# A change to a kernel

A Trainium2 kernel in Tile. Each change is traced through the code before it is run; then its result is given, and at the end why.

## The inputs

From the reference program:

~~~python
D_MODEL = 2048
BATCH = 1
SEQ = 512
DEPTH = 1
HEAD_DIM = 128
N_HEADS_TOTAL = D_MODEL // HEAD_DIM
N_HEADS_A = N_HEADS_TOTAL // 2
N_HEADS_B = N_HEADS_TOTAL - N_HEADS_A
DIFF_QK_DIM = HEAD_DIM // 2
WIDTH_A = N_HEADS_A * HEAD_DIM
WIDTH_B = N_HEADS_B * HEAD_DIM
MIX_WIDTH = WIDTH_A + WIDTH_B
IN_PROJ_WIDTH = 3 * WIDTH_A + 3 * WIDTH_B
DILATED_PATTERNS = ((128, 1), (512, 4), (2048, 16))
D_FF = -(-8 * D_MODEL // (3 * 256)) * 256
ROPE_THETA = 10000.0
RMS_EPS = 1e-6
Q_BLOCK = 128
kernel_name = "hymba_dilated_diffattn_swiglu_block"
_drawn_inputs = setup_inputs
def setup_inputs(seed: int = 0) -> dict:
    key = jax.random.key(seed)
    ks = jax.random.split(key, 20)
    f32 = jnp.float32
    def nrm(k, shape, scale):
        return jax.random.normal(k, shape, f32) * scale
    def gain(k):
        return 1.0 + nrm(k, (DEPTH, D_MODEL), 0.05)
    x = jax.random.normal(ks[0], (BATCH, SEQ, D_MODEL), f32)
    c = jax.random.normal(ks[1], (BATCH, D_MODEL), f32)
    offset = jax.random.randint(ks[2], (BATCH, 1), 0, 4096, dtype=jnp.int32)
    positions = offset + jnp.arange(SEQ, dtype=jnp.int32)[None, :]
    return {
        "x": x,
        "c": c,
        "positions": positions,
        "w_ada": nrm(ks[3], (DEPTH, D_MODEL, 6 * D_MODEL), 0.5 * D_MODEL ** -0.5),
        "b_ada": nrm(ks[4], (DEPTH, 6 * D_MODEL), 0.02),
        "g_pre_attn": gain(ks[5]),
        "w_in": nrm(ks[6], (DEPTH, D_MODEL, IN_PROJ_WIDTH), D_MODEL ** -0.5),
        "g_out_a": 1.0 + nrm(ks[7], (DEPTH, HEAD_DIM), 0.05),
        "lambda_q1": nrm(ks[8], (DEPTH, DIFF_QK_DIM), 0.1),
        "lambda_k1": nrm(ks[9], (DEPTH, DIFF_QK_DIM), 0.1),
        "lambda_q2": nrm(ks[10], (DEPTH, DIFF_QK_DIM), 0.1),
        "lambda_k2": nrm(ks[11], (DEPTH, DIFF_QK_DIM), 0.1),
        "g_subln_b": 1.0 + nrm(ks[12], (DEPTH, HEAD_DIM), 0.05),
        "w_out": nrm(ks[13], (DEPTH, MIX_WIDTH, D_MODEL), MIX_WIDTH ** -0.5),
        "g_post_attn": gain(ks[14]),
        "g_pre_ffn": gain(ks[15]),
        "w_gate": nrm(ks[16], (DEPTH, D_MODEL, D_FF), D_MODEL ** -0.5),
        "w_up": nrm(ks[17], (DEPTH, D_MODEL, D_FF), D_MODEL ** -0.5),
        "w_down": nrm(ks[18], (DEPTH, D_FF, D_MODEL), D_FF ** -0.5),
        "g_post_ffn": gain(ks[19]),
    }
def setup_inputs(seed=0):
    import zlib
    import numpy as np
    out = dict(_drawn_inputs(seed))
    spreads = {}
    factors = {'g_pre_attn': 4.086,
     'g_out_a': 4.675,
     'lambda_q1': 5.218,
     'lambda_k1': 53.05,
     'lambda_q2': 64.0,
     'g_subln_b': 6.436,
     'g_post_attn': 3.52,
     'g_pre_ffn': 2.808,
     'g_post_ffn': 4.0,
     'lambda_k2': 8.0}
    for name, (base, spread) in spreads.items():
        noise = np.random.default_rng([zlib.crc32(name.encode()), seed]).standard_normal(out[name].shape)
        drawn = base * np.exp(spread * noise) if base else spread * noise
        out[name] = __import__('jax').numpy.asarray(drawn.astype(out[name].dtype))
    for name, factor in factors.items():
        out[name] = (out[name] * factor).astype(out[name].dtype)
    return out
~~~

## The kernel

This version passes the check below. Parts that the changes do not touch are left out, as marked.

~~~python
import math
import concourse.bass as bass
from concourse import mybir
F = mybir.dt.float32
R = mybir.dt.float32r
I32 = mybir.dt.int32
AF = mybir.ActivationFunctionType
OP = mybir.AluOpType
S, D, DFF = 512, 2048, 5632
KC = D // 128
EPS = 1e-6
SCALE_A = 128 ** -0.5
# ... lines 13 to 28 left out
def body(tc, t):
# ... lines 30 to 33 left out
    with ctx:
        cp = ctx.enter_context(tc.tile_pool(name="consts", bufs=1))
        up = ctx.enter_context(tc.tile_pool(name="units", bufs=1))
        wp = ctx.enter_context(tc.tile_pool(name="weights", bufs=3))
        sp = ctx.enter_context(tc.tile_pool(name="small", bufs=8))
        dp = ctx.enter_context(tc.tile_pool(name="spill", bufs=1, space=bass.MemoryType.DRAM))
        pp = ctx.enter_context(tc.tile_pool(name="psum", bufs=1, space=bass.MemoryType.PSUM))
        ctx.enter_context(tc.manual_schedule())
        def U(tag, shape, dt=F, name=None):
            return up.tile(shape, dt, tag=tag, name=name or tag)
        def PS(b, shape=(128, 512)):
            return pp.tile(list(shape), F, tag=f"b{b}", name=f"b{b}")
        cst = cp.tile([128, 310], F, name="cst")
        ident, col, colg, c_in = cst[:, 0:128], cst[:, 128:288], cst[:, 288:294], cst[:, 294:310]
# ... lines 48 to 52 left out
        tabs = U("T0", [128, 4, 512], name="tabs")
# ... lines 54 to 231 left out
        def mm_x(ps, whi, wlo, ahi, alo, start, stop, **kw):
            pe.matmul(ps, ahi, whi, start=start, stop=False, **kw)
            pe.matmul(ps, ahi, wlo, start=False, stop=False, **kw)
            pe.matmul(ps, alo, whi, start=False, stop=stop, **kw)
# ... lines 236 to 251 left out
        steps = []
        def add(kind, src, mm, **kw):
            steps.append(dict(kind=kind, src=src, mm=mm, **kw))
            return len(steps) - 1
        from collections import defaultdict
        start_ev = defaultdict(list)
        pe_ev = defaultdict(list)
        mid_ev = defaultdict(list)
        post_ev = defaultdict(list)
        aux = defaultdict(list)
# ... lines 262 to 266 left out
        bank = {}
        V = {}
        QK = {}
        def proj_group_w(kcs, banks, key, korder=range(KC)):
# ... lines 271 to 274 left out
                def mm(hi, lo, half, j=j):
                    if j == 0 and half == 0:
                        for b in range(n):
                            bank[key, b] = PS(banks[b])
                    hi4 = hi.rearrange("p (k c) -> p k c", k=kcs)
                    lo4 = lo.rearrange("p (k c) -> p k c", k=kcs)
                    work = [(b, k) for b in range(n) for k in range(kcs)]
                    h = len(work) // 2
                    for b, k in (work[:h] if half == 0 else work[h:]):
                        kc = korder[j * kcs + k]
                        c = slice(128 * b, 128 * b + 128)
                        mm_w(bank[key, b], hi4[:, k, c], lo4[:, k, c], *hh(kc),
                             j == 0 and k == 0, j == ntile - 1 and k == kcs - 1)
# ... lines 288 to 292 left out
                def mm(hi, lo, half, j=j):
                    hi4 = hi.rearrange("p (k c) -> p k c", k=2)
                    lo4 = lo.rearrange("p (k c) -> p k c", k=2)
                    for tb in (0, 1) if half == 0 else (2, 3):
                        if j == 0:
                            bank[key, tb] = PS(banks[tb])
                        for k in range(2):
                            kc = 2 * j + k
                            mm_x(bank[key, tb], hi4[:, k, :], lo4[:, k, :],
                                 *hh(kc, slice(128 * tb, 128 * tb + 128)), kc == 0, kc == KC - 1)
# ... lines 303 to 307 left out
                def mm(hi, lo, half, j=j):
                    kc = KORDER2[j]
                    if j == 0 and half == 0:
                        for b in range(8):
                            bank[key, b] = PS(b)
                    if half == 0:
                        for tb in range(4):
                            mm_x(bank[key, tb], hi[:, 0:512], lo[:, 0:512], *hh(kc, slice(128 * tb, 128 * tb + 128)),
                                 j == 0, j == KC - 1)
                    else:
                        for b in range(4):
                            c = slice(512 + 128 * b, 640 + 128 * b)
                            mm_w(bank[key, 4 + b], hi[:, c], lo[:, c], *hh(kc), j == 0, j == KC - 1)
# ... lines 321 to 370 left out
        units = []
# ... lines 372 to 504 left out
        def place_unit(n, kind, head, qbs, hn, s):
            s0, s0b, s1, s1b, s2 = unit_stages(n, kind, head, qbs)
# ... lines 507 to 551 left out
        post_late = defaultdict(list)
# ... lines 553 to 555 left out
        post_end = defaultdict(list)
# ... lines 557 to 642 left out
        for part in range(2):
# ... lines 644 to 685 left out
        def a_head(h):
            bk = [0, 1] if h % 2 == 0 else [2, 3]
# ... lines 688 to 701 left out
        LR = ["R4", "R5", "R8", "R9", "R6", "R7", "R10", "R11"]
        KP_ORDER = [4, 5, 6, 7, 0, 1, 2, 3]
        def mix_split(hf, kc):
# ... lines 705 to 709 left out
            hi, lo = mixhl[hf, kc // 8][:, kc % 8, :], mixhl[hf, 2 + kc // 8][:, kc % 8, :]
# ... lines 711 to 713 left out
        for hf in range(2):
            for r in range(2):
                for jj, kp in enumerate(KP_ORDER):
                    for cl in range(2):
                        cg = 2 * r + cl
                        def mm(hi, lo, half, hf=hf, r=r, jj=jj, kp=kp, cl=cl):
                            hi4 = hi.rearrange("p (k c) -> p k c", k=2)
                            lo4 = lo.rearrange("p (k c) -> p k c", k=2)
                            tb = half
                            if jj == 0:
                                bank["wo", hf, r, cl, tb] = PS(4 * r + 2 * cl + tb)
                            for k in range(2):
                                kc = 2 * kp + k
                                ts_ = slice(128 * tb, 128 * tb + 128)
                                mm_x(bank["wo", hf, r, cl, tb], hi4[:, k, :], lo4[:, k, :],
                                     mixhl[hf, kc // 8][:, kc % 8, ts_], mixhl[hf, 2 + kc // 8][:, kc % 8, ts_],
                                     jj == 0 and k == 0, jj == 7 and k == 1)
# ... lines 731 to 733 left out
        for jj, kp in enumerate(KP_ORDER):
            for k in range(2):
                kc = 2 * kp + k
                s = wsteps[0, 0, jj, 0]
                post_ev[(W0 - 3, W0 - 2, W0 - 1, W0)[jj] if jj < 4 else s - 4].append(lambda kc=kc: mix_split(0, kc))
                post_ev[wsteps[0, 1, jj, 0]].append(lambda kc=kc: mix_split(1, kc))
        SA = {}
        def sa(name, j, tb, lo):
            if name[0] == "E":
# ... lines 743 to 749 stand in the diff
            for gu in range(2):
                for kh in range(2):
                    for j in range(4):
                        def mm(hi, lo, half, hf=hf, gu=gu, kh=kh, j=j):
                            hi4 = hi.rearrange("p (k c) -> p k c", k=2)
                            lo4 = lo.rearrange("p (k c) -> p k c", k=2)
                            tb = half
                            if kh == 0 and j == 0:
                                bank["f0", hf, gu, tb] = PS(2 * gu + tb)
                            for k in range(2):
                                a = f"A{hf + 1}{kh + 1}"
                                mm_x(bank["f0", hf, gu, tb], hi4[:, k, :], lo4[:, k, :],
                                     sa(a, 2 * j + k, tb, 0), sa(a, 2 * j + k, tb, 1),
                                     kh == 0 and j == 0 and k == 0, kh == 1 and j == 3 and k == 1)
                        add("w", wgu[0, 2 * gu + kh, j], mm)
        F1 = len(steps)
        SLOTS = [("m1", "A11", "X"), ("P", "E1", "Y"), ("Q", "E2", "X"), ("Y2", "E4", "Y"), ("R", "E3", "X"),
                 ("m2", "A12", "W"), ("T", "A22", "X")]
        rawt, USE = {}, {}
        def s_bank(g, kind):
            return {"X": (0, 1) if g % 2 else (2, 3), "Y": (4, 5), "W": (6, 7)}[kind]
        for g in range(1, 11):
            for name, a, bk in SLOTS:
                for j in range(4):
                    def mm(hi, lo, half, g=g, name=name, a=a, bk=bk, j=j):
                        hi4 = hi.rearrange("p (k c) -> p k c", k=2)
                        lo4 = lo.rearrange("p (k c) -> p k c", k=2)
                        tb = half
                        first = name in ("m1", "P", "m2") and j == 0
                        if first:
                            bank["s", g, bk, tb] = PS(s_bank(g, bk)[tb])
                        for k in range(2):
                            mm_x(bank["s", g, bk, tb], hi4[:, k, :], lo4[:, k, :],
                                 sa(a, 2 * j + k, tb, 0), sa(a, 2 * j + k, tb, 1),
# ... lines 784 to 822 stand in the diff
        def ada_use(n, ch, half):
            def go(raw):
                ada_dot(raw, half, red[:, 2 + n, half, ch:ch + 1])
            return go
        silud = dp.tile([128, 2048], F, name="silud")
# ... lines 828 to 835 left out
        rowd = dp.tile([2, 16, 128], F, name="rowd")
        def ada_row(n, b):
            which = n - 2
            r = red[:, 2 + n, 0, :]
            def go_dve():
                dve.tensor_tensor(r, r, red[:, 2 + n, 1, :], op=OP.add)
                dve.tensor_tensor(r, r, cslice(6 + 2 * which), op=OP.add)
                dve.tensor_tensor(r, r, cslice(7 + 2 * which), op=OP.mult)
# ... lines 844 to 854 stand in the diff
            return go_dve, go_pe, load
        for i in range(W0, W0 + NW):
            dve_cost[i] += 0.6
        for i, c in dve_late.items():
            dve_cost[i] += c
        todo = [(hn, k, h, qbs) for hn, (k, h) in enumerate(order)
                for qbs in (((0,), (1,), (2,), (3,)) if k == "B" else ((0, 1), (2,), (3,)))]
        ada_todo = [(n, ch, hf) for n in (2, 0, 1) for ch in range(16) for hf in range(2)]
# ... lines 863 to 880 left out
        for i in range(W0 + 60):
# ... lines 882 to 905 left out
            while ada_todo and i < W0 + 46 and i >= 1 and t_dve + 1.14 <= t_end + (M_ADA if i < W0 else M_ADAW) and \
                    t_dma + 1.45 <= t_end + M_DMA and len(aux[i]) < NAUX:
                t_dma += 1.45
                n, ch, hf = ada_todo.pop(0)
# ... lines 910 to 915 left out
                elif n == 2 and ch == 15 and hf:
                    row = ada_row(2, 6)
                    post_end[i].append(row[0])
                    mid_ev[i + 2].insert(0, row[1])
                    rows_todo.append(row[2])
            if rows_todo and scored is not None and i > scored:
                start_ev[i].append(rows_todo.pop())
            t_pe = t_end
        for h in range(4, 8):
            place_late(h, h + 8, W0 + 1 + (h - 4))
        assert not todo and not rq and not rows_todo, (len(todo), len(rq))
        assert not ada_todo
# ... lines 928 to 943 stand in the diff
        XU = {0: "P1", 1: "P4", 2: "P1", 3: "P4"}
        def wo_alloc(hf):
            for tb in (2 * hf, 2 * hf + 1):
                HF["u", tb] = U(UU[tb], [128, 2048], name=f"u{tb}")
                HF["ss", tb] = sp.tile([128, 8], F, name="wss", tag="wss", bufs=4)
        def wo_xload(hf):
            for tb in (2 * hf, 2 * hf + 1):
                HF["x", tb] = U(XU[tb], [128, 2048], name=f"x{tb}")
                sync.dma_start(HF["x", tb], xtok[tb])
        def wo_evac(hf, r, cl, tl_):
            tb = 2 * hf + tl_
            cg = 2 * r + cl
            ps = bank["wo", hf, r, cl, tl_]
# ... lines 957 to 959 left out
        def rstd(ss, n):
            if n > 1:
                dve.reduce_sum(ss[:, 5:6], ss[:, 0:n], axis=mybir.AxisListType.X)
                src = ss[:, 5:6]
            else:
                src = ss[:, 0:1]
            dve.tensor_scalar(ss[:, 6:7], src, 1.0 / D, EPS, op0=OP.mult, op1=OP.add)
            pool.tensor_tensor(ss[:, 7:8], ss[:, 6:7], mhalf[:, 0:1], op=OP.pow)
# ... lines 968 to 983 left out
        def h2_tr(hf, i, b):
            st = {}
            def go_pe():
# ... lines 987 to 992 left out
            def go_v():
                ps = st["p"]
# ... lines 995 to 1002 left out
                for k in range(2):
                    a = f"A{hf + 1}{k + 1}"
                    hi, lo = SA[a, 0][:, i, :], SA[a, 1][:, i, :]
# ... lines 1006 to 1009 left out
        class Pieces:
            def __init__(self):
                self.free = []
            def add(self, *pieces):
                self.free += pieces
            def get(self, only=None):
                for n, p in enumerate(self.free):
                    if only is None or p[0] in only:
                        return self.free.pop(n)
                return None
        stage, rawp = Pieces(), Pieces()
        def cut(tag, name, n=2):
            v = U(tag, [128, n, 1024], name=name)
            return [(tag, v[:, k, :]) for k in range(n)]
        def v3(p, a):
            return p[1].rearrange("p (a c) -> p a c", a=a)
        esum = {}
        def e_load(j):
            if j < 8:
                p = stage.get()
                sync.dma_start(v3(p, 4), h2d[j])
                esum[j] = p
        def e_sums(j):
            h, e = v3(esum[j], 4), stage.get()
            o = v3(e, 4)
            dve.tensor_tensor(o[:, 0, :], h[:, 2, :], h[:, 3, :], op=OP.subtract)
            dve.tensor_tensor(o[:, 1, :], o[:, 0, :], h[:, 0, :], op=OP.subtract)
            dve.tensor_tensor(o[:, 2, :], h[:, 0, :], h[:, 2, :], op=OP.subtract)
# ... lines 1038 to 1071 stand in the diff
            for tb in range(2):
                g, dst = bank["f0", hf, 0, tb], v3(p, 2)[:, tb, :]
                act.activation(dst, g, AF.Sigmoid)
                dve.tensor_tensor(dst, dst, g, op=OP.mult)
        def f0_up(hf):
            for tb in range(2):
                dst = v3(ffn["f0", hf], 2)[:, tb, :]
                dve.tensor_tensor(dst, dst, bank["f0", hf, 1, tb], op=OP.mult)
        def s_copy(g, what, bk):
            p = ffn[g, what] = stage.get()
# ... lines 1082 to 1097 left out
        def s_act2a(g):
            tmp = ffn[g, "c21"] = stage.get()
            for tb in range(2):
                act.activation(v3(tmp, 2)[:, tb, :], bank["s", g, "X", tb], AF.Sigmoid)
                dve.tensor_tensor(v3(tmp, 2)[:, tb, :], v3(tmp, 2)[:, tb, :], bank["s", g, "X", tb], op=OP.mult)
        def s_act2b(g):
            tmp, y = ffn[g, "c21"][1], ffn.pop((g, "y1"))
            dve.tensor_tensor(tmp, tmp, y[1], op=OP.mult)
            stage.add(y)
        def stage_alloc(n):
            if n == 0:
                stage.add(*cut("P6", "stage6"))
                sb = U("SB", [128, 1024], name="stageb")
# ... lines 1111 to 1131 stand in the diff
            at(4).append(lambda g=g: s_copy(g, "s1", "X"))
            at(8).append(lambda g=g: s_copy(g, "y1", "Y"))
            at(12).append(lambda g=g: s_copy(g, "u2", "X"))
            at(16).append(lambda g=g: s_comb(g, "u2", "Y", OP.subtract))
            at(20).append(lambda g=g: s_copy(g, "u3", "X"))
            at(21).append(lambda g=g: s_c22(g))
            at(24).append(lambda g=g: s_comb(g, "s1", "W", OP.add))
            at(25).append(lambda g=g: s_act1(g))
# ... lines 1140 to 1162 stand in the diff
                wloads.pop(0)
                rawp_of[g, n, j] = p
                rawt[g, n, j] = p[1]
                sync.dma_start(p[1], wgu[g, q, j])
        def w_sums(e):
            for g in range(1, 11):
                k = e - F1 - 28 * (g - 1)
                for j in range(4):
                    if k - j == -4:
# ... lines 1172 to 1179 stand in the diff
            p = e + 2
# ... lines 1181 to 1202 stand in the diff
            post_ev[w1 + 1 + i // 2].append(lambda cl=cl, tl_=tl_: wo_evac(0, 0, cl, tl_))
        start_ev[w1 + 4].append(lambda: wo_xload(0))
        b1 = wsteps[1, 0, 0, 0]
        for i, (cl, tl_) in enumerate([(0, 0), (0, 1), (1, 0), (1, 1)]):
            post_ev[b1 + i // 2].append(lambda cl=cl, tl_=tl_: wo_evac(0, 1, cl, tl_))
        post_ev[b1 + 2].append(lambda: [rstd(HF["ss", tb], 4) for tb in (0, 1)])
        post_ev[b1 + 3].append(lambda: wo_res(0))
        post_ev[b1 + 4].append(lambda: wo_res(1))
        post_ev[b1 + 5].append(lambda: rstd(HF["ss", 0], 1))
        post_ev[b1 + 6].append(lambda: (wo_norm(0), rstd(HF["ss", 1], 1)))
# ... lines 1213 to 1220 left out
        for i, (cl, tl_) in enumerate([(0, 0), (0, 1), (1, 0), (1, 1)]):
# ... lines 1222 to 1224 left out
        for i, (cl, tl_) in enumerate([(0, 0), (0, 1), (1, 0), (1, 1)]):
            post_ev[b1].append(lambda cl=cl, tl_=tl_: wo_evac(1, 1, cl, tl_))
        post_ev[b1 + 1].append(lambda: [rstd(HF["ss", tb], 4) for tb in (2, 3)])
        post_ev[b1 + 2].append(lambda: wo_res(2))
        post_ev[b1 + 3].append(lambda: (wo_res(3), rstd(HF["ss", 2], 1)))
        post_ev[b1 + 4].append(lambda: (wo_norm(2), rstd(HF["ss", 3], 1)))
        post_ev[b1 + 5].append(lambda: (wo_norm(3), h2_alloc(1)))
        for i in range(8):
            a, b = h2_tr(1, i, 4 + i % 4)
# ... lines 1234 to 1258 stand in the diff
            queue.append(("w", i))
            for j in range(len(aux[i])):
                queue.append(("a", i, j))
        cons = []
        for i in range(-LA, NSTEP):
            if i + LA < NSTEP and i + LA >= 0 and steps[i + LA]["src"] is not None:
                cons.append(("w", i + LA))
            if i >= 0:
                for j in range(len(aux[i])):
                    cons.append(("a", i, j))
        raws = {}
# ... lines 1270 to 1282 stand in the diff
                sync.dma_start(w, src)
                raws[it] = w
                ptr[0] += 1
        def take(it):
            assert cons[used[0]] == it, (cons[used[0]], it)
            used[0] += 1
            return raws.pop(it)
        hl = {}
        def do_hi(i):
            if i < NSTEP:
                raw = take(("w", i)) if steps[i]["src"] is not None else steps[i]["prov"]()
                hi = wp.tile([128, 1024], R, name="w_hi", tag="hi", bufs=3)
# ... lines 1295 to 1298 left out
        def do_lo(i):
            if i < NSTEP:
                raw, hi = hl[i]
                lo = wp.tile([128, 1024], R, name="w_lo", tag="lo", bufs=3)
# ... lines 1303 to 1348 left out
                p1_load_ada(s + 3)
                p1_load_w(s + 3)
        pump_loads()
        for i in range(4):
            late_load(i)
# ... lines 1354 to 1360 stand in the diff
            early = W0 <= i < W0 + 16
            if early:
                do_hi(i + LA)
                do_lo(i + LA)
            for _, f in sorted(pe_ev[i], key=lambda z: z[0]):
# ... lines 1366 to 1368 left out
            s = steps[i]
# ... lines 1370 to 1388 left out
            for j, (src, f) in enumerate(aux[i]):
                f(take(("a", i, j)))
                pump_loads()
            w_free(i)
            w_sums(i)
# ... lines 1394 to 1421 stand in the diff
    A = lambda n: np.asarray(inp[n])
    con = np.ascontiguousarray
    arr = {}
    x = A("x")[0]
    arr["xtok"] = con(x.reshape(4, 128, 2048))
    arr["positions"] = con(A("positions").reshape(1, 512))
    arr["lam"] = con(np.concatenate([A("lambda_q1"), A("lambda_k1"), A("lambda_q2"), A("lambda_k2")], 0))
    wa = A("w_ada")[0]
    ba = A("b_ada")[0]
# ... lines 1431 to 1464 left out
    tiles = []
# ... lines 1466 to 1482 left out
    vgrp(2048 + 512)
    arr["win"] = con(np.concatenate(tiles, 0))
    arr["wout"] = con(A("w_out")[0].reshape(8, 2, 128, 4, 512).transpose(3, 0, 2, 1, 4)).reshape(4, 8, 128, 1024)
    gu = np.empty((11, 2, 2, 4, 128, 2, 512), f32)
# ... lines 1487 to 1493 stand in the diff
    import concourse.bacc as bacc
    import concourse.tile as tile
    from concourse.bass_utils import run_bass_kernel_spmd
    nc = bacc.Bacc("TRN2", target_bir_lowering=False, num_devices=1)
# ... lines 1498 to 1507 left out
~~~

## The check

Each version is built for the chip and then run in the instruction-level simulator with its race detector on. The run must end, and the outputs must be finite and agree with the reference within bounds. A version can fail by a data race, a semaphore race, a deadlock, NaN or inf, wrong values, a read of memory that it has not written, or a refusal by the build. The simulator fills memory that was never written with NaN and refuses most reads of bytes that still belong to an earlier tile. Tile gives a tile its slot at its first write; tiles of one tag take their slots in the order in which the code first writes them, while other ready work may be reordered; a deadlock over slots is found when the kernel is built. The race detector takes semaphore waits and drains, with what follows from them, as order. Queue order serves between TensorE's matmuls and transposes, except in the row-tile case below; on another engine it does not order a compute instruction's write after an earlier compute instruction's read, whatever the distance. It also counts as data races, when nothing orders them, two engines on one PSUM bank and 32-partition quadrant, reads included; two matmuls from different row tiles of one tiling mode into one bank and quadrant; and two Pool instructions in which different Q7 cores both read or both write the same 16 partitions, the cores being counted from each operand's start partition. A wait on an engine's compute instruction covers its earlier compute instructions. Most reads of SBUF or PSUM bytes last written under another tensor's name are refused, padding included.

## Change 1, to the kernel above

~~~diff
--- before.py
+++ after.py
@@ -743,7 +743,8 @@
                 e = SA[name[0], lo, j // 2]
                 return e[:, j % 2, int(name[1]) - 1, 128 * tb:128 * tb + 128]
             return SA[name, lo][:, j, 128 * tb:128 * tb + 128]
-        act2d = dp.tile([22, 128, 2, 512], F, name="act2d")
+        ACOMBO = {"A11": 0, "A12": 1, "A22": 2, "E1": 3, "E3": 4, "E2": 5, "E4": 6}
+        acts = dp.tile([7, 11, 128, 2, 2, 256], F, name="acts")
         wgu = t["wgu"]
         F0 = len(steps)
         for hf in range(2):
@@ -784,39 +785,43 @@
                                  first and k == 0, j == 3 and k == 1, skip_group_check=True)
                     add("s", None, mm, prov=lambda g=g, name=name, j=j: rawt[g, USE[name], j])
         D0 = len(steps)
-        wd = t["wdown"]
-        acthl, actf = {}, {}
-        def act_load(n):
-            if n < 88:
-                u = actu[n // 2 % 2][:, n % 2, :, :]
-                sync.dma_start(u, act2d[n % 22])
-                actf[n] = u
-        for cg in range(4):
-            for jj in range(22):
-                def mm(hi, lo, half, cg=cg, jj=jj):
-                    if jj == 0 and half == 0:
-                        for tb in range(4):
-                            bank["d", cg, tb] = PS(4 * (cg % 2) + tb)
-                    hi4 = hi.rearrange("p (k c) -> p k c", k=2)
-                    lo4 = lo.rearrange("p (k c) -> p k c", k=2)
-                    ahi, alo = acthl[cg, jj]
-                    for tb in (2 * half, 2 * half + 1) if half in (0, 1) else (half - 2,):
-                        for k in range(2):
-                            ts_ = slice(128 * tb, 128 * tb + 128)
-                            mm_x(bank["d", cg, tb], hi4[:, k, :], lo4[:, k, :], ahi[:, k, ts_], alo[:, k, ts_],
-                                 jj == 0 and k == 0, jj == 21 and k == 1)
-                def prep(part, cg=cg, jj=jj):
-                    src = actf[22 * cg + jj]
-                    if part == 0:
-                        hl_ = U(("R6", "R7", "R10")[(22 * cg + jj) % 3], [128, 4, 512], R, name="acthl")
-                        ahi, alo = hl_[:, 0:2, :], hl_[:, 2:4, :]
-                        act.activation(ahi, src, AF.Copy)
-                        acthl[cg, jj] = (ahi, alo)
-                    else:
-                        ahi, alo = acthl[cg, jj]
-                        dve.tensor_tensor(alo, src, ahi.bitcast(F), op=OP.subtract)
-                        act_load(22 * cg + jj + 3)
-                add("w", wd[cg, jj], mm, prep=prep)
+        wds = t["wds"]
+        DB = {"X": (0, 1), "Y": (4, 5), "Z": (2, 3), "W": (6, 7)}
+        DP = {"m1": ("A11", "X"), "P": ("E1", "Y"), "R": ("E3", "Z"), "Y2": ("E4", "W"),
+              "Q": ("E2", "X"), "m2": ("A12", "Y"), "T": ("A22", "Z")}
+        DUSE = {"m1": "C", "P": "C", "Q": "C", "T": "C", "R": "B12", "Y2": "B22", "m2": "B21"}
+        dseq, dpos = [], {}
+        for c in range(2):
+            seq = []
+            if c == 0:
+                seq += [("m1", 0), ("m1", 1), ("P", 0), ("m1", 2), ("P", 1), ("R", 0), ("Y2", 0), ("R", 1), ("Y2", 1)]
+            else:
+                seq += [("m1", 0), ("m1", 1), ("P", 0), ("R", 0), ("Y2", 0), ("m1", 2), ("P", 1), ("R", 1), ("Y2", 1)]
+            for j in range(2, 11):
+                seq += [("m1", j + 1)] * (j < 10) + [("P", j), ("R", j), ("Y2", j)]
+            for j in range(11):
+                seq += [("Q", j), ("m2", j)]
+            seq += [("T", j) for j in range(11)]
+            for name, j in seq:
+                dpos[c, name, j] = D0 + len(dseq)
+                dseq.append((c, name, j))
+        atile, draw = {}, {}
+        for c, name, j in dseq:
+            def mm(hi, lo, half, c=c, name=name, j=j):
+                a, bk = DP[name]
+                hi4 = hi.rearrange("p (k c) -> p k c", k=2)
+                lo4 = lo.rearrange("p (k c) -> p k c", k=2)
+                at = atile[c, name, j]
+                tb = half
+                first = j == 0 and name not in ("Q", "T")
+                if first:
+                    bank["d", c, name, tb] = PS(DB[bk][tb])
+                ps = bank["d", c, {"Q": "m1", "T": "R"}.get(name, name), tb]
+                for k in range(2):
+                    ts_ = slice(128 * tb, 128 * tb + 128)
+                    mm_x(ps, hi4[:, k, :], lo4[:, k, :], at[:, 0, k, ts_], at[:, 1, k, ts_],
+                         first and k == 0, j == 10 and k == 1, skip_group_check=True)
+            add("d", None, mm, prov=lambda c=c, name=name, j=j: draw[c, DUSE[name], j])
         NSTEP = len(steps)
         adar = t["adar"]
         GTG = {}
@@ -844,11 +849,11 @@
             def go_pe():
                 ps = PS(b, (128, 128))
                 pe.transpose(ps[0:16, :], r, ident)
-                row = tabs[0:16, 3, 0:128] if n == 2 else U("P3", [16, 128], name="row")
+                row = tabs[0:16, 3, 0:128] if n == 2 else U("R1", [16, 128], name="row")
                 act.activation(row, ps[0:16, :], AF.Copy)
                 act.dma_start(rowd[which], row)
             def load():
-                GTG[which] = U("P2" if which == 0 else "R11", [128, 4, 512], name=f"gtg{which}")
+                GTG[which] = U("P2" if which == 0 else "R5", [128, 4, 512], name=f"gtg{which}")
                 src = rowd[which]
                 act.dma_start(GTG[which].rearrange("p a n -> p (a n)"), bass.AP(
                     tensor=src.tensor, offset=src.offset, ap=[[0, 128], [1, 2048]]))
@@ -928,16 +933,21 @@
         ada_todo = [(3, ch, hf) for ch in range(16) for hf in range(2)]
         start_ev[W0 + 50].append(lambda: [act.dma_start(silud[:, 1024 * h:1024 * h + 1024], silu_h[h]) for h in range(2)])
         def silu_back():
-            v = U("P0", [128, 2048], name="silu_back")
+            v = U("R1", [128, 2048], name="silu_back")
             sync.dma_start(v, silud)
             silu_h[:] = [v[:, 0:1024], v[:, 1024:2048]]
-        start_ev[D0].append(silu_back)
-        for i, (n, ch, hf) in enumerate(ada_todo):
-            aux[D0 + 2 + i].append((adar[n, ch, hf], ada_use(n, ch, hf)))
-        row = ada_row(3, 3)
-        post_late[D0 + 34].append(row[0])
-        mid_ev[D0 + 35].insert(0, row[1])
-        start_ev[D0 + 36].append(row[2])
+        start_ev[D0 + 8].append(silu_back)
+        dots = {}
+        gtf_at = ([dpos[0, "Y2", j] for j in (7, 8, 9)] + [dpos[0, "m2", j] for j in range(4, 11)] +
+                  [dpos[0, "T", j] for j in range(11)] + [dpos[1, "Y2", j] for j in (1, 3, 5, 7, 9)] +
+                  [dpos[1, "m2", j] for j in range(1, 7)])
+        for i, (n, ch, hf) in zip(gtf_at, ada_todo, strict=True):
+            dots[i] = (n, ch, hf)
+        row = ada_row(3, 7)
+        gtf_end = gtf_at[-1]
+        post_end[gtf_end + 1].append(row[0])
+        mid_ev[gtf_end + 2].insert(0, row[1])
+        start_ev[gtf_end + 3].append(row[2])
         x2d = dp.tile([4, 128, 2048], F, name="x2d")
         HF = {}
         UU = {0: "P0", 1: "P3", 2: "P0", 3: "P3"}
@@ -1038,34 +1048,67 @@
             dve.tensor_tensor(o[:, 3, :], h[:, 1, :], o[:, 1, :], op=OP.add)
             stage.add(esum[j])
             esum[j] = e
+        def e_hi(j):
             if ("E", 0, 0) not in SA:
                 for lo, tags in enumerate((LR[4:], ("P2", "P5", "P0", "P3"))):
                     for m in range(4):
                         SA["E", lo, m] = U(tags[m], [128, 2, 4, 256], R, name=f"e{lo}{m}")
-            act.activation(SA["E", 0, j // 2][:, j % 2], o, AF.Copy)
+            act.activation(SA["E", 0, j // 2][:, j % 2], v3(esum[j], 4), AF.Copy)
         def e_lo(j):
             hi, lo = SA["E", 0, j // 2][:, j % 2], SA["E", 1, j // 2][:, j % 2]
             dve.tensor_tensor(lo, v3(esum[j], 4), hi.bitcast(F), op=OP.subtract)
             stage.add(esum.pop(j))
+        actv = {}
         def act_tr(g, half, src, banks):
             st = {}
             def go_pe():
                 a = v3(src(), 2)
-                for n in range(2):
-                    st[n] = ps = PS(banks[n], (128, 2, 256))
-                    for f in range(2):
+                for f in range(2):
+                    st[f] = ps = PS(banks[f], (128, 2, 256))
+                    for n in range(2):
                         for tl_ in range(2):
                             c = 128 * (2 * n + f)
-                            pe.transpose(ps[:, f, 128 * tl_:128 * tl_ + 128], a[:, tl_, c:c + 128], ident)
+                            pe.transpose(ps[:, n, 128 * tl_:128 * tl_ + 128], a[:, tl_, c:c + 128], ident)
             def go_v():
                 stage.add(src())
-                p = stage.get()
-                v = v3(p, 4)
-                for n in range(2):
-                    act.activation(v[:, 2 * n:2 * n + 2, :], st[n], AF.Copy)
-                    act.dma_start(act2d[2 * g + n][:, :, 256 * half:256 * half + 256], v[:, 2 * n:2 * n + 2, :])
+                p = actv[g, f"v{half}"] = stage.get()
+                for f in range(2):
+                    act.activation(v3(p, 4)[:, 2 * f:2 * f + 2, :], st[f], AF.Copy)
+            return go_pe, go_v
+        def act_e(g, which):
+            e = actv[g, f"e{which}"] = stage.get()
+            e2, a, b = v3(e, 2), v3(actv[g, "v0"], 2), v3(actv[g, "v1"], 2)
+            if which == 0:
+                dve.tensor_tensor(e2[:, 0, :], b[:, 0, :], b[:, 1, :], op=OP.subtract)
+                dve.tensor_tensor(e2[:, 1, :], a[:, 0, :], b[:, 0, :], op=OP.subtract)
+            else:
+                dve.tensor_tensor(e2[:, 0, :], v3(actv[g, "e0"], 2)[:, 0, :], a[:, 0, :], op=OP.subtract)
+                dve.tensor_tensor(e2[:, 1, :], a[:, 1, :], e2[:, 0, :], op=OP.add)
+        APART = {"v0": (0, 0, 2), "v1": (2, 1, 1), "e0": (3, 0, 2), "e1": (5, 0, 2)}
+        def act_hi(g, what):
+            p, h = actv[g, what], stage.get()
+            c0, a, n = APART[what]
+            act.activation(v3(h, 2)[:, a:a + n, :].bitcast(R), v3(p, 2)[:, a:a + n, :], AF.Copy)
+            actv[g, what + "h"] = h
+        def act_lo(g, what):
+            p, h = v3(actv[g, what], 2), v3(actv[g, what + "h"], 2)
+            c0, a, n = APART[what]
+            p, h = p[:, a:a + n, :], h[:, a:a + n, :]
+            dve.tensor_tensor(p.bitcast(R), p, h, op=OP.subtract)
+        def act_out(g, what):
+            c0, a, n = APART[what]
+            for part, w in enumerate((what + "h", what)):
+                p = actv.pop((g, w))
+                sync.dma_start(acts[c0:c0 + n, g, :, part].rearrange("c p k t -> p c k t"),
+                               p[1].rearrange("p (c k t) -> p c k t", c=2, k=2)[:, a:a + n])
                 stage.add(p)
-            return go_pe, go_v
+        def act_parts(g, at):
+            post_end[at].append(lambda: act_e(g, 0))
+            post_end[at + 1].append(lambda: act_e(g, 1))
+            for n, what in enumerate(("e0", "e1", "v0", "v1")):
+                post_end[at + 2 + 3 * n].append(lambda what=what: act_hi(g, what))
+                post_end[at + 3 + 3 * n].append(lambda what=what: act_lo(g, what))
+                start_ev[at + 4 + 3 * n].append(lambda what=what: act_out(g, what))
         ffn = {}
         def f0_gate(hf):
             p = ffn["f0", hf] = stage.get()
@@ -1111,21 +1154,26 @@
                 stage.add(("SB", sb))
             else:
                 stage.add(*cut("T0", "stage0"))
+                p1_ = cut("P1", "raw1")
+                stage.add(p1_[0])
+                rawp.add(p1_[1])
         post_ev[F0 + 2].append(lambda: stage_alloc(0))
         post_ev[F0 + 9].append(lambda: f0_gate(0))
         post_ev[F0 + 16].append(lambda: stage_alloc(1))
         post_ev[F0 + 17].append(lambda: f0_up(0))
         post_ev[F0 + 25].append(lambda: f0_gate(1))
         post_ev[F0 + 33].append(lambda: f0_up(1))
-        for hf, at in ((0, F0 + 19), (1, F0 + 35)):
+        for hf, at in ((0, F0 + 32), (1, F0 + 36)):
             a, b = act_tr(0, hf, lambda hf=hf: ffn["f0", hf], (6, 7))
             pe_ev[at].append((0, a))
             post_ev[at].append(b)
+        act_parts(0, F0 + 36)
         for j in range(8):
-            at = F0 + 17 + 5 * j // 2
+            at = F0 + 16 + 5 * j // 2
             start_ev[at - 3].append(lambda j=j: e_load(j))
             post_end[at].append(lambda j=j: e_sums(j))
-            post_end[at + 1].append(lambda j=j: e_lo(j))
+            post_end[at + 1].append(lambda j=j: e_hi(j))
+            post_end[at + 2].append(lambda j=j: e_lo(j))
         for g in range(1, 11):
             b0 = F1 + 28 * (g - 1)
             at = lambda k: post_ev[b0 + k]
@@ -1140,23 +1188,23 @@
             last = g == 10
             at(28).append(lambda g=g: s_act2a(g))
             at(29).append(lambda g=g: s_act2b(g))
-            a, b = act_tr(g, 0, lambda g=g: ffn[g, "s1"], (4, 5))
-            pe_ev[b0 + 28].append((0, a))
-            post_ev[b0 + 28].append(b)
+            a, b = act_tr(g, 0, lambda g=g: ffn[g, "s1"], (6, 7))
+            pe_ev[b0 + 27].append((0, a))
+            post_ev[b0 + 27].append(b)
             a, b = act_tr(g, 1, lambda g=g: ffn[g, "c21"], (6, 7))
-            k = 30 if last else 32
-            pe_ev[b0 + k].append((0, a))
-            post_ev[b0 + k].append(b)
+            pe_ev[b0 + 31].append((0, a))
+            post_ev[b0 + 31].append(b)
+            act_parts(g, b0 + 31)
         rawp_of = {}
         wloads = sorted((F1 + 28 * (g - 1) + at + j, F1 + 28 * (g - 1) + end + j, g, n, q, j)
                         for g in range(1, 11) for n, q, at, end in
-                        (("P", 2, -8, -5), ("B11", 0, -6, -4), ("B22", 3, -1, 2), ("R", 2, 6, 9), ("B21", 1, 14, 16))
+                        (("P", 2, -8, -5), ("B11", 0, -6, -4), ("B22", 3, -1, 2), ("R", 2, 6, 11), ("B21", 1, 14, 16))
                         for j in range(4))
         USE.update({"m1": "B11", "P": "P", "Q": "P", "Y2": "B22", "R": "R", "m2": "B21", "T": "P"})
         def w_load(e):
             while wloads and wloads[0][0] <= e:
                 at, end, g, n, q, j = wloads[0]
-                p = rawp.get(("R2", "R8", "P1", "P4") if g == 10 and n in ("P", "B21") else None)
+                p = rawp.get()
                 if p is None:
                     assert end > e, (e, wloads[0])
                     return
@@ -1172,8 +1220,9 @@
                         pool.dma_start(rawt[g, "P", j], wgu[g, 0, j], accum_op=OP.add)
                     elif k - j == 4:
                         dve.tensor_tensor(rawt[g, "P", j], rawt[g, "P", j], rawt[g, "B22", j], op=OP.add)
-                    elif k - j == 7:
-                        pool.dma_start(rawt[g, "P", j], wgu[g, 1, j], accum_op=OP.add)
+                    elif k - j == 20:
+                        dve.tensor_tensor(rawt[g, "P", j], rawt[g, "P", j], rawt[g, "B21", j], op=OP.add)
+                        rawp.add(rawp_of.pop((g, "B21", j)))
                     elif k - j == 10:
                         pool.dma_start(rawt[g, "R", j], wgu[g, 3, j], accum_op=OP.add)
         def w_free(e):
@@ -1181,22 +1230,86 @@
             if F1 <= p < D0:
                 g, r = divmod(p - F1, 28)
                 k, j = divmod(r, 4)
-                if SLOTS[k][0] not in ("P", "Q"):
+                if SLOTS[k][0] not in ("P", "Q", "m2"):
                     rawp.add(rawp_of.pop((g + 1, USE[SLOTS[k][0]], j)))
         actu = []
         def raw_lend(n):
             for _ in range(n):
                 w = wp.tile([128, 1024], F, name="w_lent", tag="raw", bufs=NRAW)
                 rawp.add(("raw", w))
-        post_end[F0 + 20].append(lambda: rawp.add(*cut("P1", "raw1"), *cut("P4", "raw4")))
+        post_end[F0 + 17].append(lambda: rawp.add(*cut("P4", "raw4")))
         post_end[F1 - 4].append(lambda: raw_lend(3))
         post_end[F1 - 3].append(lambda: raw_lend(1))
         post_end[F1].append(lambda: rawp.add(*cut("R2", "raw2"), *cut("R8", "raw8")))
-        def d_begin():
-            actu.extend(U(u, [128, 2, 2, 512], name="actf") for u in ("P2", "P5"))
-            for n in range(3):
-                act_load(n)
-        post_end[D0 - 6].append(d_begin)
+        apool = Pieces()
+        post_end[D0 - 7].append(lambda: apool.add(*cut("R0", "a0"), *cut("R4", "a4"), *cut("R6", "a6")))
+        post_end[D0 - 7].append(lambda: rawp.add(*[p for u in ("R10", "R11", "P2", "P5") for p in cut(u, "raw" + u)]))
+        draw_of, dots_of, a_of = {}, {}, {}
+        dloads = []
+        for c in range(2):
+            for j in range(11):
+                dloads += [(dpos[c, "m1", j] - 7, dpos[c, "m1", j] - 4, c, "C", 0, j),
+                           (dpos[c, "P", j] - 8, dpos[c, "P", j] - 5, c, "B12", 1, j),
+                           (dpos[c, "R", j] - 8, dpos[c, "R", j] - 5, c, "B22", 3, j),
+                           (dpos[c, "m2", j] - 7, dpos[c, "m2", j] - 4, c, "B21", 2, j)]
+        dloads += [(i - 5, i - 2, 2, "dot", 0, i) for i in dots]
+        dloads.sort()
+        aloads = [(i - 5, *dseq[i - D0]) for i in range(D0, NSTEP)]
+        STAGE_RAW = ("P6", "T0", "SB", "P1")
+        XTAGS = ("P1", "P4", "R2", "R8")
+        def d_load(e):
+            while aloads and aloads[0][0] <= e:
+                c, name, j = aloads[0][1:]
+                p = apool.get()
+                assert p is not None, (e, aloads[0])
+                aloads.pop(0)
+                a_of[c, name, j] = p
+                v = p[1].rearrange("p (h k t) -> p h k t", h=2, k=2)
+                sync.dma_start(v, acts[ACOMBO[DP[name][0]], j])
+                atile[c, name, j] = v.bitcast(R)
+            while dloads and dloads[0][0] <= e:
+                at, end, c, n, q, j = dloads[0]
+                p = None
+                if c == 1 and n == "C":
+                    p = rawp.get([u for u in ("raw", "R10", "R11", "P2", "P5", *STAGE_RAW) if u not in XTAGS])
+                elif c == 1:
+                    p = rawp.get(XTAGS)
+                if p is None:
+                    p = rawp.get()
+                if p is None:
+                    assert end > e, (e, dloads[0], len(apool.free))
+                    break
+                dloads.pop(0)
+                draw_of[c, n, j] = p
+                draw[c, n, j] = p[1]
+                sync.dma_start(p[1], adar[dots[j]] if n == "dot" else wds[c, q, j])
+        def d_sums(e):
+            def add_(a, b):
+                dve.tensor_tensor(draw[a], draw[a], draw[b], op=OP.add)
+            if e in dots:
+                ada_use(*dots[e])(draw[2, "dot", e])
+                rawp.add(draw_of.pop((2, "dot", e)))
+            for c in range(2):
+                for j in range(11):
+                    if e == dpos[c, "P", j] - 4:
+                        add_((c, "C", j), (c, "B12", j))
+                    if e == dpos[c, "R", j] - 4:
+                        add_((c, "B12", j), (c, "B22", j))
+                    if e == dpos[c, "Y2", j]:
+                        add_((c, "C", j), (c, "B22", j))
+                        rawp.add(draw_of.pop((c, "B22", j)))
+                    if e == dpos[c, "R", j]:
+                        rawp.add(draw_of.pop((c, "B12", j)))
+                    if e == dpos[c, "m2", j]:
+                        add_((c, "C", j), (c, "B21", j))
+                        rawp.add(draw_of.pop((c, "B21", j)))
+                    if e == dpos[c, "T", j] - 2:
+                        rawp.add(draw_of.pop((c, "C", j)))
+            if e - 1 >= D0:
+                apool.add(a_of.pop(dseq[e - 1 - D0]))
+        def d_more():
+            rawp.add(*stage.free)
+            stage.free = []
         w1 = wsteps[0, 1, 0, 0]
         post_ev[w1].insert(0, lambda: wo_alloc(0))
         for i, (cl, tl_) in enumerate([(0, 0), (0, 1), (1, 0), (1, 1)]):
@@ -1234,25 +1347,62 @@
             pe_ev[b1 + 8 + i].append((0, a))
             post_ev[b1 + 8 + i].append(b)
         out = t["out"]
-        def d_alloc():
-            for tb in range(4):
-                HF["du", tb] = U(f"R{tb}", [128, 4, 512], name=f"du{tb}")
-                HF["dss", tb] = sp.tile([128, 8], F, name="dss", tag="wss", bufs=4)
-        def d_evac(cg, tb):
-            ps = bank["d", cg, tb]
-            u = HF["du", tb][:, cg, :]
-            act.activation(u, ps, AF.Square, accum_out=HF["dss", tb][:, cg:cg + 1])
-            if cg == 0:
-                dve.tensor_copy(u, ps)
-            else:
-                dve.tensor_tensor(u, ps, GTG[1][:, cg, :], op=OP.mult)
-        def d_gain(tb):
-            u = HF["du", tb][:, 0, :]
-            dve.tensor_tensor(u, u, GTG[1][:, 0, :], op=OP.mult)
+        DU = ("R3", "R9", "P0", "P3")
+        def du(c, q, tb):
+            t_ = 2 * (q // 2) + tb
+            if ("du", t_) not in HF:
+                HF["du", t_] = U(DU[t_], [128, 4, 512], name=f"du{t_}")
+                HF["dss", t_] = sp.tile([128, 8], F, name="dss", tag="wss", bufs=4)
+            return HF["du", t_][:, 2 * c + q % 2, :]
+        def d_copy(c, q, name):
+            for tb in range(2):
+                act.activation(du(c, q, tb), bank["d", c, name, tb], AF.Copy)
+        def d_comb(c, q, name, op, tbs=(0, 1)):
+            for tb in tbs:
+                dve.tensor_tensor(du(c, q, tb), du(c, q, tb), bank["d", c, name, tb], op=op)
+        def d_c12(c):
+            for tb in range(2):
+                dve.tensor_tensor(du(c, 1, tb), bank["d", c, "Y2", tb], du(c, 3, tb), op=OP.add)
+        sq = {}
+        def d_sq(c, q, tbs=(0, 1)):
+            if "t" not in sq:
+                sq["t"] = U("R7", [128, 4, 512], name="sq")
+            for tb in tbs:
+                t_, cg = 2 * (q // 2) + tb, 2 * c + q % 2
+                act.activation(sq["t"][:, tb, :], du(c, q, tb), AF.Square, accum_out=HF["dss", t_][:, cg:cg + 1])
+        def d_gain(c, q, tbs=(0, 1)):
+            for tb in tbs:
+                u = du(c, q, tb)
+                dve.tensor_tensor(u, u, GTG[1][:, 2 * c + q % 2, :], op=OP.mult)
+        for c in range(2):
+            p = dpos
+            post_ev[p[c, "m1", 10] + 1].append(lambda c=c: d_copy(c, 0, "m1"))
+            post_ev[p[c, "P", 10] + 1].append(lambda c=c: d_copy(c, 3, "P"))
+            post_ev[p[c, "Y2", 10] + 1].append(lambda c=c: d_c12(c))
+            post_ev[p[c, "Y2", 10] + 2].append(lambda c=c: d_comb(c, 3, "R", OP.subtract))
+            post_ev[p[c, "Q", 10] + 1].append(lambda c=c: (d_copy(c, 2, "m1"), d_comb(c, 1, "m1", OP.subtract)))
+            post_ev[p[c, "m2", 10] + 1].append(lambda c=c: d_comb(c, 0, "m2", OP.add))
+            post_ev[p[c, "m2", 10] + 2].append(lambda c=c: d_comb(c, 3, "m1", OP.subtract))
+            post_ev[p[c, "m2", 10] + 3].append(lambda c=c: (d_sq(c, 0), d_sq(c, 1)))
+            post_ev[p[c, "m2", 10] + 4].append(lambda c=c: d_sq(c, 3))
+            if c == 0:
+                post_ev[p[c, "T", 10] + 1].append(lambda c=c: d_comb(c, 2, "R", OP.add))
+                post_ev[p[c, "T", 10] + 2].append(lambda c=c: d_sq(c, 2))
+        for n, (c, q) in enumerate(((0, 0), (0, 1), (0, 2), (0, 3))):
+            post_end[gtf_end + 8 + 2 * n].append(lambda c=c, q=q: d_gain(c, q))
+        for n, q in enumerate((0, 1, 3)):
+            post_end[dpos[1, "m2", 10] + 5 + n].append(lambda q=q: d_gain(1, q))
         def d_out(tb, c0, n):
             u = HF["du", tb].rearrange("p c n -> p (c n)")[:, c0:c0 + n]
             dve.scalar_tensor_tensor(u, u, HF["dss", tb][:, 7:8], HF["x2", tb][:, c0:c0 + n], op0=OP.mult, op1=OP.add)
             (act if tb == 3 and (c0 // n) % 2 else sync).dma_start(out[tb][:, c0:c0 + n], u)
+        def x2_load(tb):
+            HF["x2", tb] = U(XTAGS[tb], [128, 2048], name=f"x2_{tb}")
+            sync.dma_start(HF["x2", tb], x2d[tb])
+        for tb in range(4):
+            start_ev[dpos[1, "T", 0] + 1 + tb].append(lambda tb=tb: x2_load(tb))
+        for tb in range(2):
+            post_end[NSTEP - 4].append(lambda tb=tb: rstd(HF["dss", tb], 4))
         LA = 2
         queue = []
         for i, s in enumerate(steps):
@@ -1270,13 +1420,8 @@
         ptr = [0]
         used = [0]
         NRAW = 4
-        gate = [False]
-        def open_gate():
-            gate[0] = True
-            pump_loads()
-        post_end[D0 - 6].append(open_gate)
         def pump_loads():
-            while ptr[0] < len(cons) and ptr[0] < used[0] + NRAW and (gate[0] or cons[ptr[0]][1] < D0):
+            while ptr[0] < len(cons) and ptr[0] < used[0] + NRAW:
                 it = cons[ptr[0]]
                 w = wp.tile([128, 1024], F, name="w_raw", tag="raw", bufs=NRAW)
                 src = steps[it[1]]["src"] if it[0] == "w" else aux[it[1]][it[2]][0]
@@ -1354,7 +1499,7 @@
         for i in range(LA):
             do_hi(i)
             do_lo(i)
-        NLAST = 3
+        NLAST = 2
         for i in range(NSTEP):
             for f in start_ev[i]:
                 f()
@@ -1394,28 +1539,23 @@
             w_load(i)
             for f in post_end[i]:
                 f()
-            if i == D0 + 5:
-                d_alloc()
-            r, k = divmod(i - D0, 22)
-            if 1 <= r and i >= D0 and k < 2:
-                for tb in (2 * k, 2 * k + 1):
-                    d_evac(r - 1, tb)
-            k = i - D0 - 66
-            if i - D0 in (46, 48, 50, 52):
-                d_gain((i - D0 - 46) // 2)
-            if k in (10, 12, 14, 16):
-                tb = (k - 10) // 2
-                HF["x2", tb] = U(LR[tb], [128, 2048], name=f"x2_{tb}")
-                sync.dma_start(HF["x2", tb], x2d[tb])
+            d_sums(i)
+            d_load(i)
+            if i == D0 + 15:
+                d_more()
         last = range(NSTEP - NLAST, NSTEP)
-        for tb in range(4):
+        for tb in range(2):
+            for q in range(2):
+                d_out(tb, 1024 * q, 1024)
+        for tb in range(2):
             for i in last:
-                steps[i]["mm"](*hl[i], 2 + tb)
-            d_evac(3, tb)
-            rstd(HF["dss", tb], 4)
-            n = 512 if tb == 3 else 1024
-            for q in range(2048 // n):
-                d_out(tb, n * q, n)
+                steps[i]["mm"](*hl[i], tb)
+            d_comb(1, 2, "R", OP.add, (tb,))
+            d_sq(1, 2, (tb,))
+            rstd(HF["dss", 2 + tb], 4)
+            d_gain(1, 2, (tb,))
+            for q in range(4):
+                d_out(2 + tb, 512 * q, 512)
 def prepare(inp):
     import numpy as np
     f32 = np.float32
@@ -1487,7 +1627,8 @@
     for n, k in enumerate(("w_gate", "w_up")):
         gu[:, n] = A(k)[0].reshape(4, 2, 2, 128, 11, 512).transpose(4, 2, 0, 3, 1, 5)
     arr["wgu"] = gu.reshape(11, 4, 4, 128, 1024)
-    arr["wdown"] = con(A("w_down")[0].reshape(22, 2, 128, 4, 512).transpose(3, 0, 2, 1, 4)).reshape(4, 22, 128, 1024)
+    wd = A("w_down")[0].reshape(11, 2, 2, 128, 2, 2, 512).transpose(4, 2, 5, 0, 3, 1, 6)
+    arr["wds"] = con(wd).reshape(2, 4, 11, 128, 1024)
     return arr
 def kernel(**inputs):
     import numpy as np
~~~

### Trace

**Step 1, hunks.**
- `act2d` becomes `acts[7, 11, 128, 2, 2, 256]` in DRAM, with the index table `ACOMBO`.
- The plain down projection becomes 154 steps of kind `"d"`: seven products for each column half `c`, on banks X(0,1), Z(2,3), Y(4,5), W(6,7).
- `ada_row` moves to tags R1 and R5. `silu_back` moves to R1, and its 32 dots go to named steps.
- `e_sums` is split, and `act_tr` is reordered by `f`. `act_e`, `act_hi`, `act_lo` and `act_out` are new.
- `stage` gains half of P1. `act_tr` banks become (6,7). B21 is now added on DVE.
- New are `apool`, `d_load`, `d_sums`, `d_more`, the new evacuations, and `x2_load` on P1, P4, R2, R8.
- The load gate goes, `NLAST` is 2, and the tail and the weight layout are rewritten.

**Step 2, is the product scheme right?** `reshape(11,2,2,128,2,2,512)` with `transpose(4,2,5,0,3,1,6)` gives q = 2·(row half) + column half, so q = 0,1,2,3 is B11,B12,B21,B22. `act_tr` takes `c = 128 * (2 * n + f)`, so f is the same row half and n is k. `act_e` makes E1 = A21−A22, E3 = A11−A21, E2 = E1−A11 and E4 = A12+E2; `APART` stores them at 3,4,5,6, as `ACOMBO` reads them.
- q0: A11·B11 + A12·B21.
- U = m1 after Q = A11·B11 + E2(B11+B12+B22).
- q2: U + E3(B12+B22) + A22(B11+B12+B21+B22) = A21·B11 + A22·B21.
- q1: E4·B22 + E1(B11+B12) − U = A11·B12 + A12·B22.
- q3: E1(B11+B12) − E3(B12+B22) − U = A21·B12 + A22·B22.

All four are correct.

**Step 3, do in-place weight sums meet their readers in time?** Offsets are from D0; hi is made two steps ahead, before `d_sums`. For c=0: m1_0 is 0, P_0 2, R_0 5, Y2_0 6. C += B12 comes at −2, just after m1_0's hi. B12 += B22 comes at 1, with R_0's hi at 3. C += B22 comes at 6, after P_0. Middle trip: P_2 is 10, its sum is at 6, and m1_2 is at 3. Last: Y2_10 is 43, Q_10 64, m2_10 65, T_10 76. C += B21 is at 65, and T_10's hi at 74. For c=1: m1_0 is 77 and P_0 79; the sum at 75 follows m1_0's hi in that same step. The lo half lies partly in lines left out; Tile keeps the traced order.

**Step 4, can a PSUM bank be taken too early?** P is copied at 42 and m2 takes Y at 45. m1 is copied at 38 and Q resumes it at 44 without `start`, in the same bank, so by the Trainium skill's PSUM page it adds where the bits are set. No other group shares that bank. U is last read at 67 and c=1's m1 begins at 77. T's sum is read at 77 and c=1's R_0 comes at 80. `act_tr` for g=10 uses 6,7 at D0+3, and Y2_0 starts at 6. `ada_row(3, 7)` transposes at 136, when W was last read at 121. g=10's X is (2,3), read at D0, and Z starts at 5. No overlap is found.

**Step 5, apool.** Six pieces from R0, R4, R6. Step e loads e+5 after `apool.add(a_of.pop(dseq[e - 1 - D0]))`, so e..e+5 are held: exactly six. Loads begin at −5 and pieces arrive at −7. The E operands on R6 end at D0−12, A11 at D0−25. The tags of the A tiles are in lines left out.

**Step 6, stage.** There are six pieces. Group 0: `e_load`s hold at most three beside two `f0` pieces. At F0+38, v0, v1, s1, e0, e1, e0h make six; the store at F0+40 frees two. At F0+44, s1, y1, u2, v0, v1, v0h make six, freed at 46. Later groups repeat one step earlier, again with a maximum of six, provided u3 and y1 have gone by then; `s_act2b` returns y1, while the u3 lines are left out.

**Step 7, rawp before F1, now three pieces instead of four.** At F1−8 P0, −7 P1, −6 B11_0. P2 waits, with end −3 > −6. Three are lent at −4; at −3 P2, B11_1, P3 take them. At −2 `w_free` returns B11_0 and one was lent at −3, so B11_2 and B11_3 load before their ends. In a middle group the demand at k=9 is 12 against 11; R_3 waits to k=10, when B22_0 returns, and its end is 14. That closes within the R deadline.

**Step 8, can x2 claim a tile still in use?** `x2_load` begins at 144 while C of c=1 lives to 151. C prefers pieces outside `XTAGS`: raw 4, R10, R11, P2, P5 8, and at least three of P6, T0, SB. At 70, dots hold at most six and old C four, so at least five remain; dots drain by 76. The eleven C pieces therefore stay outside `XTAGS`. B21_10 ends at 142 and dots at 134. The fallback `rawp.get()` is not reached for C.

**Step 9, are the acts bytes written before being read?** Group 10 stores e0 at D0+7, e1 at 10, v0 at 13, v1 at 16. m1_10 loads at 32, P_10 at 36, T_10 at 71. v1 writes only half a piece, and the store takes `[:, a:a+n]`, the written half. `e1` reads `e0` before `act_lo` overwrites it. Tile orders the DRAM tile's stores and loads.

**Step 10, operand legality.** `v.bitcast(R)` feeds matmul bytes that a DMA brought in as F. The values were rounded by engine writes through `bitcast(R)`, so the numbers hold. Whether the builder demands an R-typed producer directly before the matmul, the Trainium skill does not say. It stays the main doubt. Each new DVE instruction has at most one PSUM input. The kind `"d"` is tested, if at all, in lines left out.

**Step 11, the tail.** Gain row: 32 steps in `gtf_at` (3+7+11+5+6) satisfy `strict=True`. GTG loads at 137; gains run 142 to 149, after each square (last 146). `rstd` for tb 0,1 at 150 has all four columns written. T_9 and T_10 run per tb after the loop, and their apool pieces are not reloaded. Squares precede gains for (1,2) also.

**Step 12, weighing.** The algebra, banks and pools close, some of them exactly. The riskiest new access is the x2 tile over P1, P4, R2, R8, closed by the `XTAGS` preference in `d_load`. What remains is the DMA-fed bitcast, the stage count in unseen lines and the unseen use of kind `"d"`. The forecast is a pass, with a build refusal as the likeliest alternative.

Verdict before the run: it passes the check (chance of passing: 75 in 100).

### Result

The version passed the check. It also gave the right result on a Trainium2 chip.

## Why change 1 passed

A near version deadlocked:

~~~text
DeadlockException: Deadlock detected!
Tile row_15879 (needed by I-15880, InstActivation from kernel.py::853) is waiting for a slot of tag 'R7' of pool 'units' (bufs=1); all of that tag's slots are held by sq_14576.
If the tiles on a line above must be live at the same time, raise bufs= for their tag or give some of them another tag.
  line 1645, in kernel: with tile.TileContext(nc) as tc:
~~~

From that version to this one:

~~~diff
--- before.py
+++ after.py
@@ -850,5 +850,5 @@
                 ps = PS(b, (128, 128))
                 pe.transpose(ps[0:16, :], r, ident)
-                row = tabs[0:16, 3, 0:128] if n == 2 else U("R7", [16, 128], name="row")
+                row = tabs[0:16, 3, 0:128] if n == 2 else U("R1", [16, 128], name="row")
                 act.activation(row, ps[0:16, :], AF.Copy)
                 act.dma_start(rowd[which], row)
@@ -1380,5 +1380,5 @@
             post_ev[p[c, "P", 10] + 1].append(lambda c=c: d_copy(c, 3, "P"))
             post_ev[p[c, "Y2", 10] + 1].append(lambda c=c: d_c12(c))
-            post_ev[p[c, "R", 10] + 1].append(lambda c=c: d_comb(c, 3, "R", OP.subtract))
+            post_ev[p[c, "Y2", 10] + 2].append(lambda c=c: d_comb(c, 3, "R", OP.subtract))
             post_ev[p[c, "Q", 10] + 1].append(lambda c=c: (d_copy(c, 2, "m1"), d_comb(c, 1, "m1", OP.subtract)))
             post_ev[p[c, "m2", 10] + 1].append(lambda c=c: d_comb(c, 0, "m2", OP.add))
~~~

The easiest place to break is the slot of `row`. In `units` (`bufs=1`) a tag holds one tile, and the next waits until every access to the first is done. With hunk 2's `dpos`, `gtf_end` is D0+134, so `row` is first written at D0+136. It now shares R1 with `silu_back`, whose dots end at D0+134 (that they read it through `ada_dot` is in left-out lines).

In the near version `row` used R7, the tag of `sq["t"]`. That tile is created once, at D0+68 by `d_sq(0, 0)`, and squared into again at D0+145, D0+146 and in the tail. Its slot therefore cannot be free at D0+136. The message names exactly this: `row_15879` waits for 'R7', held by `sq_14576`. The later squares are ACT instructions that come after `row`'s own ACT copy in the code, so the wait most likely closes on itself; the message names the holder, not the queue.

The other differing line matters too. `d_comb(c, 3, "R", OP.subtract)` stood at `R`+1 = D0+43, before `d_c12` at D0+44, which reads that same `du(c, 3)` as P alone. Then q1 would have the R product wrongly subtracted from it: wrong values, not run. At `Y2`+2 = D0+45 it follows. The tag rule comes from the code and the message.

The trace in hindsight. The pass was foreseen mainly by steps 2 to 4, whose algebra, sum times and banks recount correctly. Two risks that the near version shows were never tested: step 4 checks `ada_row` at 136 for banks but not its tag, and step 2 takes P as intact in `du(c, 3)` without ordering `d_c12` against the R subtraction.

Step 8 is false at "dots drain by 76": only the dots of c=0 do; eleven more run, the last at D0+134, as its own later sentence says. Step 7 is slightly off at "load before their ends": `B11_2` has its end at F1−2 and loads in that very step, which the code allows because the assert is reached only when no piece is free.

Steps 3, 5, 6 and 10 lean on left-out lines in part. The result settles, for this kernel, the bitcast operand filled by DMA, the kind `"d"` and the stage count.

To carry over. When a change puts two tiles on one tag of a `bufs=1` pool, check that the earlier tile's last access, not its first, comes before the later tile's first write. Where an evacuation updates a buffer in place, check that every reader of the old value runs earlier.
